# A change to a kernel

A Trainium2 kernel in Tile for eight cores. Each change is traced through the code before it is run; then its result is given, and at the end why.

## The inputs

From the reference program:

~~~python
D_MODEL = 1024
BATCH = 1
SEQ = 256
DEPTH = 2
HY_WIDTH = 768
HY_EMB = 33
HY_FFN = 64
HY_FAST_DECAY_PCT = 0.3
HY_SLOW_DECAY_PCT = 1.5
HY_TARGET = 1e-2
HEAD_DIM = 64
ATT_GROUPS = ((128, 1), (512, 4), (2048, 16))
HEADS_PER_GROUP = 4
N_HEADS = HEADS_PER_GROUP * len(ATT_GROUPS)
ATT_WIDTH = N_HEADS * HEAD_DIM
ATT_OUT = HEADS_PER_GROUP * HEAD_DIM
ROPE_THETA = 10000.0
N_BRANCHES = 2
IN_SPLITS = (3 * HY_WIDTH, ATT_WIDTH, ATT_WIDTH, ATT_WIDTH, D_MODEL, D_MODEL)
IN_COLS = sum(IN_SPLITS)
N_EXPERTS = 16
N_GROUPS = 4
EXPERTS_PER_GROUP = N_EXPERTS // N_GROUPS
TOP_K = 2
D_EXPERT = 512
NORM_EPS = 1e-6
MASK_VALUE = -1e30
kernel_name = "hybrid_hyena_dilated_attn_grouped_moe_encoder"
_drawn_inputs = setup_float32
def setup_float32(seed: int = 0) -> dict:
    key = jax.random.key(0)
    ks = iter(jax.random.split(key, 32))
    def nrm(shape, scale):
        return jax.random.normal(next(ks), shape, jnp.float32) * scale
    D, E, F = D_MODEL, N_EXPERTS, D_EXPERT
    C3 = 3 * HY_WIDTH
    return {
        "x": nrm((BATCH, SEQ, D), 1.0),
        "c": nrm((BATCH, D), 1.0),
        "norm1_g": 1.0 + nrm((DEPTH, D), 0.02),
        "norm2_g": 1.0 + nrm((DEPTH, D), 0.02),
        "w_ada": nrm((DEPTH, D, 6 * D), D ** -0.5),
        "b_ada": nrm((DEPTH, 6 * D), 0.02),
        "w_in": nrm((DEPTH, D, IN_COLS), D ** -0.5),
        "w_sc": nrm((DEPTH, 3, C3), 3 ** -0.5),
        "b_sc": nrm((DEPTH, C3), 0.02),
        "hf_w1": nrm((DEPTH, HY_EMB, HY_FFN), HY_EMB ** -0.5),
        "hf_b1": nrm((DEPTH, HY_FFN), 0.1),
        "hf_w2": nrm((DEPTH, HY_FFN, HY_FFN), HY_FFN ** -0.5),
        "hf_b2": nrm((DEPTH, HY_FFN), 0.1),
        "hf_w3": nrm((DEPTH, HY_FFN, HY_FFN), HY_FFN ** -0.5),
        "hf_b3": nrm((DEPTH, HY_FFN), 0.1),
        "hf_w4": nrm((DEPTH, HY_FFN, 2 * HY_WIDTH), 0.01),
        "hf_freq": 1.0 + nrm((DEPTH, HY_FFN), 0.01),
        "hy_bias": nrm((DEPTH, HY_WIDTH), 0.5),
        "w_br_h": nrm((DEPTH, HY_WIDTH, D), HY_WIDTH ** -0.5),
        "w_br_a": nrm((DEPTH, ATT_OUT, D), ATT_OUT ** -0.5),
        "w_out": nrm((DEPTH, D, D), D ** -0.5),
        "router_w": nrm((D, E), D ** -0.5),
        "router_bias": nrm((E,), 0.01),
        "moe_w1": nrm((DEPTH, E, D, F), D ** -0.5),
        "moe_w3": nrm((DEPTH, E, D, F), D ** -0.5),
        "moe_w2": nrm((DEPTH, E, F, D), F ** -0.5),
        "final_g": 1.0 + nrm((D,), 0.02),
    }
def setup_float32(seed=0):
    import zlib
    import numpy as np
    out = dict(_drawn_inputs(seed))
    spreads = {}
    factors = {'hf_freq': 8.0, 'final_g': 2.796}
    for name, (base, spread) in spreads.items():
        noise = np.random.default_rng([zlib.crc32(name.encode()), seed]).standard_normal(out[name].shape)
        drawn = base * np.exp(spread * noise) if base else spread * noise
        out[name] = __import__('jax').numpy.asarray(drawn.astype(out[name].dtype))
    for name, factor in factors.items():
        out[name] = (out[name] * factor).astype(out[name].dtype)
    return out
def setup_inputs():
    return {k: jnp.asarray(v).astype(jnp.bfloat16) for k, v in setup_float32(0).items()}
~~~

## The kernel

This version passes the check below. Parts that the changes do not touch are left out, as marked.

~~~python
import math
import ml_dtypes
import numpy as np
import concourse.bass as bass
from concourse import mybir
F32 = mybir.dt.float32
BF = mybir.dt.bfloat16
I32 = mybir.dt.int32
ACT = mybir.ActivationFunctionType
OP = mybir.AluOpType
AX = mybir.AxisListType
ALL = ("core_a", "core_b", "hbm")
GROUPS = [list(range(8))]
L, D, HY, NL = 256, 1024, 768, 2
# ... lines 15 to 30 left out
def _tables():
# ... lines 32 to 37 left out
    scale = np.full(256, 2.0 / 512)
    scale[0] = 1.0 / 512
    idft = np.concatenate([(re * scale).T, (im * scale).T], 0)
# ... lines 41 to 47 left out
    decay = dec.reshape(2, 128, 8, 96).transpose(2, 1, 0, 3).reshape(8, 128, 192)
# ... lines 49 to 52 left out
    perm = np.zeros((128, 128))
    for h in range(2):
        for i in range(32):
            perm[h * 64 + 32 + i, h * 64 + i] = -1.0
            perm[h * 64 + i, h * 64 + 32 + i] = 1.0
# ... lines 58 to 65 left out
    eps = np.array([[e1], [1024e-6 - e1]], np.float32).reshape(2, 1)
    zl = np.zeros((128, 272), np.float32)
    zl[:33, :256] = z.T
    zl[:32, 256:] = lt
    return dict(
        idf=_f32(np.eye(128)),
        cb1=_bf(np.concatenate([np.eye(128), perm, np.full((128, 128), 1.0 / 1024)], 1)),
        cb2=_bf(np.concatenate([half(dft, 2), half(idft, 4)], 1)),
        zl=_f32(zl), decay=_f32(decay),
        kcs=_f32(np.stack([kcos, ksin], 1)), qcs=_f32(np.stack([kcos, ksin], 1) / 8.0),
        mask=_bf(mask), eps=_bf(np.repeat(eps, 128, 1)),
    )
def kernel(tc, ins, outs):
    nc = tc.nc
    tb = {k: nc.inline_tensor(v, name="tab_" + k) for k, v in _tables().items()}
    out = outs[0]
    V, S, G, PE, SY = nc.vector, nc.scalar, nc.gpsimd, nc.tensor, nc.sync
    pid = SY.partition_id()
    pid_pe = PE.partition_id()
    with (
        tc.sbuf_pool(name="wp", bufs=1) as wp,
        tc.sbuf_pool(name="cp", bufs=1) as cp,
# ... lines 88 to 92 left out
    ):
        def ps(shape=(128, 512), dt=F32):
            return pp.tile(list(shape), dt, name="bank")
        ones32 = cp.tile([32, 128], BF, name="ones32")
        wada = [wp.tile([128, 6144], BF, name="wada0", tag="wada")]
        W = []
        for i in range(NL):
            W.append(dict(
# ... lines 101 to 106 left out
                w1=wp.tile([128, 2, 8, 512], BF, name=f"w1_{i}"),
# ... lines 108 to 112 left out
            )
        moe_tiles(0)
        def gate(dma, after):
            tc.add_manual_dep(dma.ins, after.ins.name, mybir.DependencyInfo(mybir.DependencyClass.Sync, mybir.DependencyReason.DATA), reason="bulk load behind an exchange")
        def load(after, *parts):
            for d in parts:
                r = SY.dma_start(out=d[0], in_=d[1])
                if after is not None:
# ... lines 121 to 127 stand in the diff
                    r.append((W[i]["qkv"][:, :, s, g * 64:(g + 1) * 64], src[:, :, g, bass.ds((pid // 2) * 64, 64)]))
            return r
        def d_hy(i):
            win = ins["w_in"][i, :, :].rearrange("(k p) c -> p k c", p=128)
            return [(W[i]["hy"][:, :, s, :], win[:, :, bass.ds(s * 768 + pid * 96, 96)]) for s in (1, 2, 0)]
        def d_gt(i):
            win = ins["w_in"][i, :, :].rearrange("(k p) c -> p k c", p=128)
            return [(W[i]["gt"][:, :, s, :], win[:, :, bass.ds(4608 + s * 1024 + pid * 128, 128)]) for s in (1, 0)]
        def d_mix(i):
            return [
                (W[i]["bra"][:], ins["w_br_a"][i, :, :].rearrange("(j p) m -> p j m", p=64)),
                (W[i]["brh"][:], ins["w_br_h"][i, :, :].rearrange("(r p) m -> p r m", p=96)),
                (W[i]["out"][:], ins["w_out"][i, :, :]),
            ]
        def d_w(i, nm, e):
            if nm == "w2":
                return (W[i]["w2"][:, e], ins["moe_w2"][i, e, :, :].rearrange("(c p) d -> p c d", p=128))
            return (W[i][nm][:, e], ins["moe_" + nm][i, e, :, :].rearrange("(k p) f -> p k f", p=128))
        cb = cp.tile([128, 1], BF, name="cb")
# ... lines 147 to 190 stand in the diff
        mod = [cp.tile([128, 48], F32, name=f"mod{i}") for i in range(NL)]
        badaT = cp.tile([128, 96], F32, name="badaT")
        def ada_mm(i, lo, hi):
            n = hi - lo
            p = ps((128, n, 2))
# ... lines 196 to 213 stand in the diff
        xT = cp.tile([128, 8, 32], F32, name="xT")
        px = ps((128, 8, 32), BF)
# ... lines 216 to 222 stand in the diff
        kcs = cp.tile([128, 2, 256], F32, name="kcs")
        qcs = cp.tile([128, 2, 128], F32, name="qcs")
        mask = cp.tile([128, 3, 256], BF, name="mask")
        w4 = cp.tile([128, 2, 96], BF, name="w4")
        decay = cp.tile([128, 2, 96], F32, name="decay")
        hyb = cp.tile([1, 2, 96], BF, name="hyb")
# ... lines 229 to 238 stand in the diff
        pt = ps((128, 69), BF)
        vec = cp.tile([128, 69], F32, name="vec")
        def vecs():
            PE.transpose(pt[:], rows[:], ident[0:69, 0:69])
            V.tensor_copy(vec[:], pt[:])
        n1g = [vec[:, 1 + 8 * i:9 + 8 * i] for i in range(2)]
        n2g = [vec[:, 21 + 8 * i:29 + 8 * i] for i in range(2)]
        fg = vec[:, 37:45]
        fil = {}
# ... lines 248 to 256 stand in the diff
        def filter_stage(n):
            p = ps((128, 256))
            if n == 0:
# ... lines 260 to 273 stand in the diff
            for c in range(2):
                PE.matmul(p[:, c, :], h[i * 64:(i + 1) * 64, c * 128:(c + 1) * 128], w4[i * 64:(i + 1) * 64].rearrange("p s c -> p (s c)"), start=True, stop=True)
            kk = tp.tile([128, 2, 2, 96], F32, name="kk", tag="ma")
            V.tensor_tensor(kk[:], p[:].rearrange("p h (s c) -> p h s c", s=2), decay[:].unsqueeze(2).to_broadcast([128, 2, 2, 96]), OP.mult)
            V.memset(kk[0:1, 0, 1, :], 0.0)
            V.tensor_tensor(kk[0:1, 0, 0, :], kk[0:1, 0, 0, :], hyb[0:1, i, :], OP.add)
            kp = tp.tile([128, 2, 96], BF, name="kp")
            km = tp.tile([128, 2, 96], BF, name="km")
            V.tensor_tensor(kp[:], kk[:, :, 0, :], kk[:, :, 1, :], OP.add)
            V.tensor_tensor(km[:], kk[:, :, 0, :], kk[:, :, 1, :], OP.subtract)
            pk = ps((128, 5, 96))
            for w in range(4):
                for c in range(2):
                    PE.matmul(pk[:, w, :], dft[:, c, w * 128:(w + 1) * 128], (kp if w < 2 else km)[:, c, :], start=c == 0, stop=c == 1)
            for c in range(2):
                PE.matmul(pk[0:1, 4, :], dft[:, c, 256:257], kp[:, c, :], start=c == 0, stop=c == 1)
            KA = cp.tile([128, 4, 96], F32, name=f"KA{i}")
            KB = cp.tile([128, 4, 96], F32, name=f"KB{i}")
            S.copy(KA[:, 0:2, :], pk[:, 0:2, :])
            S.copy(KA[:, 2:4, :], pk[:, 0:2, :])
            V.tensor_copy(KB[:, 2:4, :], pk[:, 2:4, :])
            V.tensor_copy(KA[0:1, 2, :], pk[0:1, 4, :])
            V.memset(KB[0:1, 2, :], 0.0)
            V.tensor_scalar(KB[:, 0:2, :], KB[:, 2:4, :], -1.0, None, OP.mult)
            fil[i] = (KA, KB)
        rwf = cp.tile([128, 8, 16], F32, name="rwf")
        rbf = cp.tile([32, 16], F32, name="rbf")
        def bc8(v):
            return v.unsqueeze(2).to_broadcast([128, 8, 32])
        gain = {}
        def make_gain(i, n):
            g = cp.tile([128, 8], F32, name=f"gain{i}{n}")
# ... lines 306 to 331 stand in the diff
                PE.matmul(pss[:], ones, sq[:, k, :], start=False, stop=k == 7)
            std = tp.tile([128, 32], F32, name="ms")
# ... lines 334 to 365 stand in the diff
            if evn[0] % 2:
                return S.activation(o, i_, ACT.Identity, scale=g)
            return V.tensor_scalar(o, i_, g, None, OP.mult)
        def mixer(i, hT):
            w = W[i]
            hoff = (pid_pe % 2) * 4
            def proj(lhs, m, half=False):
                n = 128 if half else 256
                p = ps((128, n))
                for k in range(8):
                    r = hT[:, bass.ds(hoff, 4), k, :] if half else hT[:, :, k, :]
                    PE.matmul(p[0:m, :], lhs(k), r, start=k == 0, stop=k == 7)
                return p
            def rope_mul(p, m, n, cs, nm):
                t1 = tp.tile([128, n], BF, name="t1" + nm)
                t2 = tp.tile([128, n], BF, name="t2" + nm)
                V.tensor_tensor(t1[0:m], p[0:m, :], cs[0:m, 0, :], OP.mult)
                V.tensor_tensor(t2[0:m], p[0:m, :], cs[0:m, 1, :], OP.mult)
                return t1, t2
            def rope_mm(t, m, n, name):
                p2 = ps((128, n))
                PE.matmul(p2[0:m, :], ident[0:m, 0:m], t[0][0:m], start=True, stop=False)
                PE.matmul(p2[0:m, :], perm[0:m, 0:m], t[1][0:m], start=False, stop=True)
                o = ap.tile([m, n], BF, name=name)
                S.copy(o[:], p2[0:m, :])
                return o
            def conv(s):
                p = proj(lambda k: w["hy"][:, k, s, :], 96)
                us = tp.tile([96, 256], F32, name=f"u{s}")
                col = lambda t: vec[0:96, 45 + i * 9 + t * 3 + s:46 + i * 9 + t * 3 + s]
                S.activation(us[:], p[0:96, :], ACT.Identity, bias=vec[0:96, 63 + i * 3 + s:64 + i * 3 + s], scale=col(1))
                def taps():
                    V.scalar_tensor_tensor(us[:, 1:256], p[0:96, 0:255], col(0), us[:, 1:256], OP.mult, OP.add)
                    V.scalar_tensor_tensor(us[:, 0:255], p[0:96, 1:256], col(2), us[:, 0:255], OP.mult, OP.add)
# ... lines 400 to 419 stand in the diff
            for c in range(2):
                PE.transpose(pz[:, c, :], zv[:, c * 128:(c + 1) * 128], ident[0:96, 0:96])
            zt = tp.tile([128, 2, 96], BF, name="zt")
            V.tensor_copy(zt[:], pz[:])
            tkb = rope_mul(pkb, 64, 256, kcs, "kb")
            tqb = rope_mul(pqb, 64, 128, qcs, "qb")
            ka = rope_mm(tka, 128, 256, "ka")
            qa = rope_mm(tqa, 128, 128, "qa")
            pv = ps((128, 2, 192))
            v = tp.tile([128, 2, 192], BF, name="v")
            for c in range(2):
                for k in range(8):
                    PE.matmul(pv[:, c, :], hC[:, k, c * 128:(c + 1) * 128], w["qkv"][:, k, 2, :], start=k == 0, stop=k == 7)
# ... lines 433 to 440 stand in the diff
                for c in range(2):
                    PE.matmul(pf[:, f, :], dft[:, c, f * 128:(f + 1) * 128], zt[:, c, :], start=c == 0, stop=c == 1)
            KA, KB = fil[i]
            m1 = tp.tile([128, 4, 96], BF, name="m1")
            V.tensor_tensor(m1[:], pf[:], KA[:], OP.mult)
            sa = ps((128, 2, 256))
            sb_ = ps((128, 256))
            for g in (0, 2, 1):
# ... lines 449 to 451 left out
                PE.matmul(o, ident, mask[:, g, :], start=True, stop=False)
                PE.matmul(o, q_, k_, start=False, stop=True)
            x0, taps0 = conv(0)
            mx = tp.tile([128, 2], F32, name="mx")
            V.tensor_reduce(mx[:, 0:1], sa[:].rearrange("p g k -> p (g k)"), AX.X, OP.max)
            V.tensor_reduce(mx[:, 1:2], sb_[:], AX.X, OP.max)
            nmx = tp.tile([128, 1], F32, name="nmx")
            V.tensor_scalar(nmx[:], mx[:, 0:1], mx[:, 1:2], -1.0, OP.max, OP.mult)
            m2 = tp.tile([128, 4, 96], BF, name="m2")
            V.tensor_tensor(m2[:, 0:2, :], pf[:, 2:4, :], KB[:, 0:2, :], OP.mult)
            V.tensor_tensor(m2[:, 2:4, :], pf[:, 0:2, :], KB[:, 2:4, :], OP.mult)
            P = tp.tile([128, 6, 128], BF, name="P")
            den = tp.tile([128, 2], F32, name="den")
            S.activation(P[:, 0:4, :].rearrange("p g k -> p (g k)"), sa[:].rearrange("p g k -> p (g k)"), ACT.Exp, bias=nmx[:], accum_out=den[:, 0:1])
            S.activation(P[:, 4:6, :].rearrange("p g k -> p (g k)"), sb_[:], ACT.Exp, bias=nmx[:], accum_out=den[:, 1:2])
            py = ps((96, 256))
            for n, m_ in enumerate((m1, m2)):
                for f in range(4):
                    PE.matmul(py[:], m_[:, f, :], idft[:, f, :], start=n == 0 and f == 0, stop=n == 1 and f == 3)
            taps0()
            rden = tp.tile([128, 1], F32, name="rden")
            V.tensor_scalar(rden[:], den[:, 0:1], den[:, 1:2], 1e-30, OP.add, OP.max)
            V.reciprocal(rden[:], rden[:])
# ... lines 475 to 481 stand in the diff
                o = pt0[:, g, :] if g < 4 else pt1[:, g - 4, :]
                PE.matmul(o, P[:, g, :], dg[:], start=True, stop=True)
            PT = tp.tile([128, 6, 128], BF, name="PT")
# ... lines 485 to 498 stand in the diff
                    PE.matmul(po[:], v[:, c, g * 64:(g + 1) * 64], PT[:, n * 2 + c, :], start=n == 0 and c == 0, stop=n == 2 and c == 1)
            ya = tp.tile([64, 128], BF, name="ya")
# ... lines 501 to 523 stand in the diff
            mh = tp.tile([128, 256], F32, name="mh")
            V.tensor_tensor(mh[:], ph[:], sg0[:], OP.mult)
            pa = ps((128, 256))
            for j in range(4):
                PE.matmul(pa[:], w["bra"][:, j, :], yaa[:, 2 * j:2 * j + 2, :], start=j == 0, stop=j == 3)
            ma = tp.tile([128, 256], F32, name="ma")
            V.tensor_tensor(ma[:], pa[:], sg1[:], OP.mult)
            mT = tp.tile([128, 256], BF, name="mT")
            V.tensor_tensor(mT[:], mh[:], ma[:], OP.add)
            part = ap.tile([128, 8, 8, 32], BF, name="part")
# ... lines 534 to 541 stand in the diff
                PE.matmul(pl[:], hf[:, k, :], rwf[:, k, :], start=k == 0, stop=k == 7)
            return pl
        def router(pl):
            t4 = lambda n, s=(32, 16): tp.tile(list(s), F32, name=n)
            sc = t4("r_sc")
            S.activation(sc[:], pl[:], ACT.Tanh, scale=0.5)
            V.tensor_scalar(sc[:], sc[:], 0.5, 0.5, OP.mult, OP.add)
            bi = t4("r_bi")
            V.tensor_tensor(bi[:], sc[:], rbf[:], OP.add)
            b4 = bi[:].rearrange("t (g e) -> t g e", g=4)
            mi = b4.unsqueeze(3).to_broadcast([32, 4, 4, 4])
            mj = b4.unsqueeze(2).to_broadcast([32, 4, 4, 4])
# ... lines 554 to 558 left out
            V.tensor_tensor(ge[:], ge[:], lt4.unsqueeze(1).to_broadcast([32, 4, 4, 4]), OP.mult)
            V.tensor_tensor(gt[:], gt[:], ge[:], OP.max)
            rk = t4("r_rk")
            V.tensor_reduce(rk[:].rearrange("t (g e) -> t g e", g=4).unsqueeze(3), gt[:], AX.X, OP.add)
# ... lines 563 to 565 left out
            V.tensor_tensor(sb2[:], sel[:], bi[:], OP.mult)
            gs = t4("r_gs", (32, 4))
            V.tensor_reduce(gs[:].unsqueeze(2), sb2[:].rearrange("t (g e) -> t g e", g=4), AX.X, OP.add)
            gi = gs[:].unsqueeze(2).to_broadcast([32, 4, 4])
            gj = gs[:].unsqueeze(1).to_broadcast([32, 4, 4])
# ... lines 571 to 574 left out
            V.tensor_tensor(g2[:], g2[:], lt4, OP.mult)
            V.tensor_tensor(g1[:], g1[:], g2[:], OP.max)
            gr = t4("r_gr", (32, 4))
            V.tensor_reduce(gr[:].unsqueeze(2), g1[:], AX.X, OP.add)
            V.tensor_scalar(gr[:], gr[:], 0.5, None, OP.is_lt)
            V.tensor_tensor(sel[:].rearrange("t (g e) -> t g e", g=4), sel[:].rearrange("t (g e) -> t g e", g=4), gr[:].unsqueeze(2).to_broadcast([32, 4, 4]), OP.mult)
            V.tensor_tensor(sel[:], sel[:], sc[:], OP.mult)
            sm = t4("r_sm", (32, 1))
            V.tensor_reduce(sm[:], sel[:], AX.X, OP.add)
            V.reciprocal(sm[:], sm[:])
            V.tensor_scalar(sel[:], sel[:], sm[:], None, OP.mult)
            dgt = tp.tile([32, 16, 32], BF, name="r_dg")
            V.tensor_tensor(dgt[:], sel[:].unsqueeze(2).to_broadcast([32, 16, 32]), ident[0:32, 0:32].unsqueeze(1).to_broadcast([32, 16, 32]), OP.mult)
# ... lines 588 to 605 stand in the diff
                    for k in range(8):
                        PE.matmul(p[:, n, :], w[nm][:, e, k, f * 128:(f + 1) * 128], hT[:, :, k, :], start=k == 0, stop=k == 7)
                return p
# ... lines 609 to 626 stand in the diff
            terms = [(e, f) for e in range(2) for f in range(4)]
            def down(k, p, ts):
                for e, f in ts:
                    PE.matmul(p[:], w["w2"][:, e, f, k * 128:(k + 1) * 128], aT[:, e, f, :], start=(e, f) == (0, 0), stop=(e, f) == (1, 3))
            bk = [ps((128, 256)) for _ in range(3)]
            for k in range(3):
                down(k, bk[k], terms[:7])
# ... lines 634 to 700 stand in the diff
        pyo = ps((32, 8, 128), BF)
        for k in range(8):
            PE.transpose(pyo[:, k, :], yb[:, k, :], ident)
        yo = ap.tile([32, 1024], BF, name="yo", tag="hC")
        S.copy(yo[:], pyo[:].rearrange("t k p -> t (k p)"))
        yall = wp.tile([32, 8, 1024], BF, name="yall", tag="w1_0")
        with tc.collective(replica_groups=GROUPS, shared_outs=[yall[:]], sems=1) as cc:
            (sem,) = cc.sems
            inc = cc.remote_dma_broadcast_einops(yall[:], yo[:], remote_sem=sem, repeat="R p f -> S p R f")
            cc.wait_inc(sem, inc, acquire=[yall[:]])
        SY.dma_start(out=out[0, :, :].rearrange("(r t) d -> t r d", r=8), in_=yall[:])
~~~

## The check

Each version is built for the chip and then run in the instruction-level simulator with its race detector on. The run must end, and the outputs must be finite and agree with the reference within bounds. A version can fail by a data race, a semaphore race, a deadlock, NaN or inf, wrong values, a read of memory that it has not written, or a refusal by the build. The simulator fills memory that was never written with NaN and refuses most reads of bytes that still belong to an earlier tile. Tile gives a tile its slot at its first write; tiles of one tag take their slots in the order in which the code first writes them, while other ready work may be reordered; a deadlock over slots is found when the kernel is built.

## Change 1, to the kernel above

~~~diff
--- before.py
+++ after.py
@@ -121,7 +121,7 @@
                     gate(r, after)
         def d_qkv(i):
             r = []
-            for s in range(3):
+            for s in (1, 0, 2):
                 base = 2304 + s * 768
                 src = ins["w_in"][i, :, base:base + 768].rearrange("(k p) (g c) -> p k g c", p=128, g=3)
                 for g in range(3):
@@ -147,44 +147,44 @@
         SY.dma_start(out=cb[:], in_=ins["c"][0, :].unsqueeze(1))
         xrow = ap.tile([32, 1024], BF, name="xrow", tag="part")
         S.dma_start(out=xrow[:], in_=ins["x"][0, :, :])
+        cb1 = cp.tile([128, 3, 128], BF, name="cb1")
+        SY.dma_start(out=cb1[:], in_=tb["cb1"][:, :].rearrange("p (a b) -> p a b", a=3))
+        ident, perm, ones = cb1[:, 0, :], cb1[:, 1, :], cb1[:, 2, :]
         SY.dma_start(out=wada[0][:, 0:2048], in_=ins["w_ada"][0, :, 0:2048])
         one1 = cp.tile([1, 1], F32, name="one1")
         tdum = cp.tile([1, 1], F32, name="tdum")
         V.memset(one1[:], 1.0)
         def table(f):
-            S.activation(tdum[:], one1[:], f)
+            return S.activation(tdum[:], one1[:], f)
         table(ACT.Silu)
-        cb1 = cp.tile([128, 3, 128], BF, name="cb1")
-        SY.dma_start(out=cb1[:], in_=tb["cb1"][:, :].rearrange("p (a b) -> p a b", a=3))
-        ident, perm, ones = cb1[:, 0, :], cb1[:, 1, :], cb1[:, 2, :]
         rows = cp.tile([69, 128], BF, name="rows")
         V.memset(rows[:], 0.0)
         V.memset(ones32[:], 1.0)
+        hw2 = cp.tile([128, 2, 128], BF, name="hw2")
+        V.memset(hw2[:], 0.0)
         wz = cp.tile([128, 512], BF, name="wz")
         V.memset(wz[:], 1.0)
         wbank = pw.tile([128, 512], F32, name="wbank")
         def warm(n):
             for _ in range(n):
                 PE.matmul(wbank[:], wz[:, 0:128], wz[:], start=True, stop=True)
-        hw2 = cp.tile([128, 2, 128], BF, name="hw2")
-        V.memset(hw2[:], 0.0)
+        epsl = cp.tile([2, 128], BF, name="epsl")
+        G.dma_start(out=epsl[:], in_=tb["eps"][:, :])
         bada = cp.tile([96, 128], BF, name="bada")
         G.dma_start(out=bada[:], in_=ins["b_ada"][:, :].rearrange("l (k p) -> (l k) p", p=128))
-        epsl = cp.tile([2, 128], BF, name="epsl")
-        G.dma_start(out=epsl[:], in_=tb["eps"][:, :])
         G.dma_start(out=rows[1:17, :], in_=ins["norm1_g"][:, :].rearrange("l (k p) -> (l k) p", p=128))
         hfw1 = cp.tile([33, 2, 64], BF, name="hfw1")
         G.dma_start(out=hfw1[:], in_=ins["hf_w1"][:, :, :].rearrange("l d f -> d l f"))
         zl = cp.tile([128, 272], F32, name="zl")
-        SY.dma_start(out=zl[:], in_=tb["zl"][:, :])
+        G.dma_start(out=zl[:], in_=tb["zl"][:, :])
         zT, ltm = zl[0:33, 0:256], zl[0:32, 256:272]
-        for n, nm in enumerate(("hf_b1", "hf_b2", "hf_b3", "hf_freq")):
-            (G if n < 2 else S).dma_start(out=rows[17 + n:18 + n, :], in_=ins[nm][:, :].rearrange("l f -> (l f)").unsqueeze(0))
-        SY.dma_start(out=rows[45:63, 0:96], in_=ins["w_sc"][:, :, :].rearrange("l t (s c) -> (l t s) c", c=768)[:, bass.ds(pid * 96, 96)])
-        SY.dma_start(out=rows[63:69, 0:96], in_=ins["b_sc"][:, :].rearrange("l (s c) -> (l s) c", c=768)[:, bass.ds(pid * 96, 96)])
-        load(None, *d_hy(0))
+        hy0 = d_hy(0)
+        load(None, *hy0[:2])
         csl = cp.tile([128, 1], F32, name="csl")
         S.activation(csl[:], cb[:], ACT.Silu)
+        table(ACT.Sqrt)
+        for n, nm in enumerate(("hf_b1", "hf_freq")):
+            G.dma_start(out=rows[17 + 3 * n:18 + 3 * n, :], in_=ins[nm][:, :].rearrange("l f -> (l f)").unsqueeze(0))
         chl = cp.tile([128, 2], BF, name="chl")
         V.tensor_copy(chl[:, 0:1], csl[:])
         V.tensor_tensor(chl[:, 1:2], csl[:], chl[:, 0:1], OP.subtract)
@@ -196,18 +196,11 @@
             for m in range(n):
                 PE.matmul(p[:, m, :], wada[i][:, (lo + m) * 128:(lo + m + 1) * 128], chl[:], start=True, stop=True)
             sb = cp.tile([128, n], F32, name=f"ada_s{i}{lo}")
-            last = V.tensor_reduce(sb[:].unsqueeze(2), p[:], AX.X, OP.add)
+            V.tensor_reduce(sb[:].unsqueeze(2), p[:], AX.X, OP.add)
             rv = cp.tile([128, 8, n], F32, name=f"ada_r{i}{lo}")
-            with tc.collective(replica_groups=GROUPS, shared_outs=[rv[:]], sems=1) as cc:
-                (sem,) = cc.sems
-                inc = cc.remote_dma_broadcast_einops(rv[:], sb[:], remote_sem=sem, repeat="R p f -> S p R f")
-                cc.wait_inc(sem, inc, acquire=[rv[:]])
-            return rv, last
-        S.dma_start(out=rows[21:37, :], in_=ins["norm2_g"][:, :].rearrange("l (k p) -> (l k) p", p=128))
-        S.dma_start(out=rows[37:45, :], in_=ins["final_g"][:].rearrange("(k p) -> k p", p=128))
-        for n, nm in enumerate(("hf_w2", "hf_w3")):
-            for l in range(2):
-                S.dma_start(out=hw2[l * 64:(l + 1) * 64, n, l * 64:(l + 1) * 64], in_=ins[nm][l, :, :])
+            return sb, rv
+        def send(cc, sem, dst, src):
+            return cc.remote_dma_broadcast_einops(dst, src, remote_sem=sem, repeat="R p f -> S p R f")
         def ada_fin(rv, i, lo, hi):
             V.tensor_reduce(mod[i][:, lo:hi].unsqueeze(2), rv[:].rearrange("p r m -> p m r"), AX.X, OP.add)
             V.tensor_tensor(mod[i][:, lo:hi], mod[i][:, lo:hi], badaT[:, i * 48 + lo:i * 48 + hi], OP.add)
@@ -216,7 +209,11 @@
         for k in range(8):
             PE.transpose(px[:, k, :], xrow[:, k * 128:(k + 1) * 128], ident[0:32, 0:32])
         V.tensor_copy(xT[:], px[:])
-        rv0, g1dep = ada_mm(0, 0, 16)
+        sb0, rv0 = ada_mm(0, 0, 16)
+        with tc.collective(replica_groups=GROUPS, shared_outs=[rv0[:]], sems=1) as cc:
+            (sem,) = cc.sems
+            inc = send(cc, sem, rv0[:], sb0[:])
+            cc.wait_inc(sem, inc, acquire=[rv0[:]])
         cb2 = cp.tile([128, 2048], BF, name="cb2")
         dft = cb2[:, 0:1024].rearrange("p (h w) -> p h w", h=2)
         idft = cb2[:, 1024:2048].rearrange("p (h w) -> p h w", h=4)
@@ -229,10 +226,6 @@
         idf = cp.tile([128, 128], F32, name="idf")
         rwb = cp.tile([128, 8, 16], BF, name="rwb")
         rbb = cp.tile([32, 16], BF, name="rbb")
-        load(g1dep,
-             (w4[:], ins["hf_w4"][:, :, :].rearrange("l d (s c) -> (l d) s c", s=2)[:, :, bass.ds(pid * 96, 96)]),
-             (decay[:].rearrange("p h c -> p (h c)"), tb["decay"][bass.ds(pid, 1), :, :].rearrange("o p f -> (o p) f")),
-             *d_qkv(0)[:2])
         pb = ps((128, 96), BF)
         PE.transpose(pb[:], bada[:], ident[0:96, 0:96])
         V.tensor_copy(badaT[:], pb[:])
@@ -248,9 +241,9 @@
         fs = {}
         def filter_setup():
             w1f = cp.tile([33, 128], F32, name="w1f")
-            V.tensor_copy(w1f[:], hfw1[:].rearrange("d l f -> d (l f)"))
+            S.copy(w1f[:], hfw1[:].rearrange("d l f -> d (l f)"))
             w23f = cp.tile([128, 2, 128], F32, name="w23f")
-            V.tensor_copy(w23f[:], hw2[:])
+            S.copy(w23f[:], hw2[:])
             fr = cp.tile([128, 1], F32, name="fr")
             V.tensor_scalar(fr[:], vec[:, 20:21], 1.0 / (2 * math.pi), None, OP.mult)
             fs.update(w1f=w1f, w23f=w23f, fr=fr)
@@ -260,14 +253,15 @@
                 PE.matmul(p[:], fs["w1f"][:], zT, start=True, stop=True)
             else:
                 PE.matmul(p[:], fs["w23f"][:, n - 1, :], fs["h"][:], start=True, stop=True)
-            y = tp.tile([128, 256], F32, name="fy", tag="u0")
+            y = tp.tile([128, 256], F32, name="fy", tag="mh")
             V.tensor_scalar(y[:], p[:], vec[:, 17 + n:18 + n], fs["fr"][:], OP.add, OP.mult)
-            r = tp.tile([128, 256], F32, name="fr_r", tag="u1")
+            r = tp.tile([128, 256], F32, name="fr_r", tag="th1")
             V.tensor_scalar(r[:], y[:], 12582912.0, 12582912.0, OP.add, OP.subtract)
-            V.tensor_tensor(y[:], y[:], r[:], OP.subtract)
-            h = tp.tile([128, 256], F32 if n < 2 else BF, name=f"fh{n}", tag=("u2", "th0", "fh")[n])
+            dep = V.tensor_tensor(y[:], y[:], r[:], OP.subtract)
+            h = tp.tile([128, 256], F32 if n < 2 else BF, name=f"fh{n}", tag=("th0", "mth0", "fh")[n])
             S.activation(h[:], y[:], ACT.Sin, scale=6.283185)
             fs["h"] = h
+            return dep
         def filter_fin(i):
             h = fs["h"]
             p = ps((128, 2, 192))
@@ -306,26 +300,9 @@
             off = 24 * n
             V.scalar_tensor_tensor(g[:], mod[i][:, off + 8:off + 16], 1.0, (n1g if n == 0 else n2g)[i], OP.add, OP.mult)
             gain[i, n] = g
-        def rstd_of_x():
-            sq = tp.tile([128, 8, 32], BF, name="sq")
-            S.activation(sq[:], xT[:], ACT.Square)
-            pss = ps((128, 32))
-            PE.matmul(pss[:], epsl[:], ones[0:2, 0:32], start=True, stop=False)
-            for k in range(8):
-                PE.matmul(pss[:], ones, sq[:, k, :], start=False, stop=k == 7)
-            rstd = tp.tile([128, 32], F32, name="rstd")
-            V.tensor_scalar(rstd[:].bitcast(I32), pss[:].bitcast(I32), -0.5, 1595932665.0, OP.mult, OP.add)
-            nt = tp.tile([128, 32], F32, name="nt")
-            for c0, c1 in ((0.703952253, 0.703952253 * 2.38924456), (0.5, 1.5)):
-                V.scalar_tensor_tensor(nt[:], rstd[:], -c0, rstd[:], OP.mult, OP.mult)
-                V.tensor_tensor(nt[:], nt[:], pss[:], OP.mult)
-                V.scalar_tensor_tensor(rstd[:], nt[:], c1, rstd[:], OP.add, OP.mult)
-            return rstd
-        def norm(xp, G8):
+        def rstd_of(xp):
             sq = tp.tile([128, 8, 32], BF, name="sq")
             S.activation(sq[:], xp, ACT.Square)
-            xg = tp.tile([128, 8, 32], F32, name="xg")
-            V.tensor_tensor(xg[:], xp, bc8(G8), OP.mult)
             pss = ps((128, 32))
             PE.matmul(pss[:], epsl[:], ones[0:2, 0:32], start=True, stop=False)
             for k in range(8):
@@ -334,32 +311,43 @@
             S.activation(std[:], pss[:], ACT.Sqrt)
             rstd = tp.tile([128, 32], F32, name="rstd")
             V.reciprocal(rstd[:], std[:])
+            return rstd
+        def norm(xp, G8):
+            xg = tp.tile([128, 8, 32], F32, name="xg")
+            V.tensor_tensor(xg[:], xp, bc8(G8), OP.mult)
+            rstd = rstd_of(xp)
             hn = tp.tile([128, 8, 32], F32, name="hn")
             V.tensor_tensor(hn[:], xg[:], rstd[:].unsqueeze(1).to_broadcast([128, 8, 32]), OP.mult)
             return hn
         def gather_h(i, n, hn):
             hb = tp.tile([128, 8, 32], BF, name="hb")
             sh = mod[i][:, 24 * n:24 * n + 8]
-            last = V.tensor_tensor(hb[:], hn[:], bc8(sh), OP.add)
+            V.tensor_tensor(hb[:], hn[:], bc8(sh), OP.add)
             hT = ap.tile([128, 8, 8, 32], BF, name="hT")
             with tc.collective(replica_groups=GROUPS, shared_outs=[hT[:]], sems=1) as cc:
                 (sem,) = cc.sems
                 inc = cc.remote_dma_broadcast_einops(hT[:].rearrange("p r k t -> p r (k t)"), hb[:].rearrange("p k t -> p (k t)"), remote_sem=sem, repeat="R p f -> S p R f")
                 cc.wait_inc(sem, inc, acquire=[hT[:]])
-            return hT, sh, last
-        def reduce_x(part):
+            return hT, sh
+        def reduce_x(part, ada=None, first=False):
             rv = ap.tile([128, 8, 256], BF, name="rv")
-            with tc.collective(replica_groups=GROUPS, shared_outs=[rv[:]], sems=1) as cc:
-                (sem,) = cc.sems
+            with tc.collective(replica_groups=GROUPS, shared_outs=[rv[:]] + ([ada[1][:]] if ada else []), sems=2) as cc:
+                sem, sem2 = cc.sems
+                if ada and first:
+                    inc2 = send(cc, sem2, ada[1][:], ada[0][:])
                 inc = cc.remote_dma_broadcast_einops(rv[:], part[:].rearrange("p s k t -> p s (k t)"), remote_sem=sem, rearrange="R p S f -> S p R f")
+                if ada and not first:
+                    inc2 = send(cc, sem2, ada[1][:], ada[0][:])
                 cc.wait_inc(sem, inc, acquire=[rv[:]])
-            table(ACT.Sqrt)
+                if ada:
+                    cc.wait_inc(sem2, inc2, acquire=[ada[1][:]])
+            dep = table(ACT.Sqrt)
             p = ps((128, 256))
             PE.matmul(p[:], idf[:], xT[:].rearrange("p k t -> p (k t)"), start=True, stop=False)
             warm(4)
             for r in range(8):
                 PE.matmul(p[:], ident, rv[:, r, :], start=False, stop=r == 7)
-            return p[:].rearrange("p (k t) -> p k t", k=8)
+            return p[:].rearrange("p (k t) -> p k t", k=8), dep
         evn = [0]
         def evac(o, i_, g):
             evn[0] += 1
@@ -400,20 +388,20 @@
                 return us, taps
             u1, taps1 = conv(1)
             u2, taps2 = conv(2)
+            if i == 0:
+                filter_stage(2)
             hC = ap.tile([128, 8, 256], BF, name="hC")
             G.tensor_copy(hC[:].rearrange("p k (r t) -> p k r t", r=8), hT[:].rearrange("p r k t -> p k r t"))
             taps1()
             taps2()
             zv = tp.tile([96, 256], BF, name="zv")
             V.tensor_tensor(zv[:], u1[:], u2[:], OP.mult)
-            if i == 0:
-                filter_stage(1)
             pka = proj(lambda k: w["qkv"][:, k, 1, 0:128], 128)
             tka = rope_mul(pka, 128, 256, kcs, "ka")
             pqa = proj(lambda k: w["qkv"][:, k, 0, 0:128], 128, True)
             tqa = rope_mul(pqa, 128, 128, qcs, "qa")
             if i == 0:
-                filter_stage(2)
+                filter_fin(0)
             pkb = proj(lambda k: w["qkv"][:, k, 1, 128:192], 64)
             pqb = proj(lambda k: w["qkv"][:, k, 0, 128:192], 64, True)
             pz = ps((128, 2, 96), BF)
@@ -433,8 +421,6 @@
             S.copy(v[:], pv[:])
             kb = rope_mm(tkb, 64, 256, "kb")
             qb = rope_mm(tqb, 64, 128, "qb")
-            if i == 0:
-                filter_fin(0)
             table(ACT.Exp)
             pf = ps((128, 4, 96))
             for f in range(4):
@@ -475,7 +461,7 @@
             dg = tp.tile([128, 128], BF, name="dg")
             V.tensor_scalar(dg[:], ident, rden[:], None, OP.mult)
             yh = tp.tile([96, 256], BF, name="yh")
-            lasth = V.tensor_tensor(yh[:], py[:], x0[:], OP.mult)
+            V.tensor_tensor(yh[:], py[:], x0[:], OP.mult)
             pt0 = ps((128, 4, 128))
             pt1 = ps((128, 2, 128))
             for g in range(6):
@@ -485,14 +471,15 @@
             S.copy(PT[:, 0:4, :], pt0[:])
             V.tensor_copy(PT[:, 4:6, :], pt1[:])
             if i == 0:
-                rvb, _ = ada_mm(0, 16, 24)
+                ada = ada_mm(0, 16, 24)
             def gates_mm(s):
                 p = proj(lambda k: w["gt"][:, k, s, :], 128)
                 th = tp.tile([128, 256], F32, name=f"th{s}")
                 return p, th
             def sigm(p, th):
-                S.activation(th[:], p[:], ACT.Tanh, scale=0.5)
+                r = S.activation(th[:], p[:], ACT.Tanh, scale=0.5)
                 V.tensor_scalar(th[:], th[:], 0.5, 0.5, OP.mult, OP.add)
+                return r
             po = ps((64, 128))
             for n, g in enumerate((0, 2, 1)):
                 for c in range(2):
@@ -501,23 +488,29 @@
             S.copy(ya[:], po[:])
             yha = ap.tile([96, 8, 256], BF, name="yha")
             yaa = ap.tile([64, 8, 128], BF, name="yaa")
-            with tc.collective(replica_groups=GROUPS, shared_outs=[yha[:], yaa[:]], sems=2) as cc:
-                s0, s1 = cc.sems
-                i1 = cc.remote_dma_broadcast_einops(yha[:], yh[:], remote_sem=s1, repeat="R p f -> S p R f")
-                i0 = cc.remote_dma_broadcast_einops(yaa[:], ya[:], remote_sem=s0, repeat="R p f -> S p R f")
+            outs_ = [yha[:], yaa[:]] + ([ada[1][:]] if i == 0 else [])
+            with tc.collective(replica_groups=GROUPS, shared_outs=outs_, sems=3) as cc:
+                s0, s1, s2 = cc.sems
+                i1 = send(cc, s1, yha[:], yh[:])
+                if i == 0:
+                    i2 = send(cc, s2, ada[1][:], ada[0][:])
+                i0 = send(cc, s0, yaa[:], ya[:])
                 cc.wait_inc(s1, i1, acquire=[yha[:]])
+                if i == 0:
+                    cc.wait_inc(s2, i2, acquire=[ada[1][:]])
                 cc.wait_inc(s0, i0, acquire=[yaa[:]])
             pg0, sg0 = gates_mm(0)
-            sigm(pg0, sg0)
+            sent = sigm(pg0, sg0)
             pg1, sg1 = gates_mm(1)
             sigm(pg1, sg1)
+            warm(2)
             if i == 0:
-                load(lasth, *d_mix(0), d_ada(24, 48))
-                ada_fin(rvb, 0, 16, 24)
+                load(sent, *d_mix(0), d_ada(24, 48))
                 V.tensor_copy(rwf[:], rwb[:])
                 V.tensor_copy(rbf[:], rbb[:])
+                ada_fin(ada[1], 0, 16, 24)
             else:
-                load(lasth, d_w(1, "w1", 1))
+                load(sent, d_w(1, "w1", 1))
             ph = ps((128, 256))
             for r in range(8):
                 PE.matmul(ph[:], w["brh"][:, r, :], yha[:, r, :], start=r == 0, stop=r == 7)
@@ -534,8 +527,8 @@
             for k in range(8):
                 p = ps((128, 256))
                 PE.matmul(p[:], w["out"][:, k * 128:(k + 1) * 128], mT[:], start=True, stop=True)
-                last = evac(part[:, :, k, :], p[:].rearrange("p (s t) -> p s t", s=8), mod[i][:, 16 + k:17 + k])
-            return part, last
+                evac(part[:, :, k, :], p[:].rearrange("p (s t) -> p s t", s=8), mod[i][:, 16 + k:17 + k])
+            return part
         def router_mm(hf):
             pl = ps((32, 16))
             for k in range(8):
@@ -588,18 +581,17 @@
             pg = ps((128, 512))
             PE.matmul(pg[:], ones32[:], dgt[:].rearrange("t e u -> t (e u)"), start=True, stop=True)
             gb = tp.tile([128, 8, 64], BF, name="r_gb")
-            last = V.tensor_copy(gb[:].rearrange("p s f -> p (s f)"), pg[:])
+            V.tensor_copy(gb[:].rearrange("p s f -> p (s f)"), pg[:])
             gr_ = ap.tile([128, 8, 64], BF, name="gates")
             with tc.collective(replica_groups=GROUPS, shared_outs=[gr_[:]], sems=1) as cc:
                 (sem,) = cc.sems
                 inc = cc.remote_dma_broadcast_einops(gr_[:], gb[:], remote_sem=sem, rearrange="R p S f -> S p R f")
                 cc.wait_inc(sem, inc, acquire=[gr_[:]])
-            return gr_[:].rearrange("p r (e t) -> p r e t", e=2), last
+            return gr_[:].rearrange("p r (e t) -> p r e t", e=2)
         def moe(i, hT, hf):
             w = W[i]
             aT = ap.tile([128, 2, 4, 256], BF, name="aT")
-            pend = []
-            gates = None
+            gates = ada = None
             def up(e, f):
                 p = ps((128, 2, 256))
                 for n, nm in enumerate(("w1", "w3")):
@@ -609,18 +601,21 @@
             def act(e, f, p):
                 th = tp.tile([128, 256], F32, name="mth", tag=("mth0", "u0", "u1", "u2")[(e * 4 + f) % 4])
                 S.activation(th[:], p[:, 0, :], ACT.Silu)
-                V.tensor_tensor(th[:], th[:], p[:, 1, :], OP.mult)
-                return V.tensor_tensor(aT[:, e, f, :].rearrange("p (r t) -> p r t", r=8), th[:].rearrange("p (r t) -> p r t", r=8), gates[:, :, e, :], OP.mult)
+                r = V.tensor_tensor(th[:], th[:], p[:, 1, :], OP.mult)
+                V.tensor_tensor(aT[:, e, f, :].rearrange("p (r t) -> p r t", r=8), th[:].rearrange("p (r t) -> p r t", r=8), gates[:, :, e, :], OP.mult)
+                return r
             pl = router_mm(hf)
             for e in range(2):
                 for f in range(4):
                     p = up(e, f)
                     if gates is None:
-                        gates, gdep = router(pl)
+                        gates = router(pl)
+                        gdep = act(e, f, p)
                         if i == 0:
                             wada.append(wp.tile([128, 6144], BF, name="wada1", tag="wada"))
                             load(gdep, d_w(0, "w3", 1), d_w(0, "w2", 0), d_w(0, "w2", 1), (wada[1][:], ins["w_ada"][1, :, :]))
-                    act(e, f, p)
+                    else:
+                        act(e, f, p)
                     if i == 0 and e == 0 and f == 3:
                         filter_fin(1)
             part = ap.tile([128, 8, 8, 32], BF, name="part")
@@ -634,67 +629,83 @@
             for k in range(8):
                 p = bk[k] if k < 3 else ps((128, 256))
                 down(k, p, terms[7:] if k < 3 else terms)
-                last = evac(part[:, :, k, :], p[:].rearrange("p (s t) -> p s t", s=8), mod[i][:, 40 + k:41 + k])
+                evac(part[:, :, k, :], p[:].rearrange("p (s t) -> p s t", s=8), mod[i][:, 40 + k:41 + k])
                 if i == 0 and k == 3:
-                    rvb, adep = ada_mm(1, 0, 48)
-                    load(adep, *d_hy(1), *d_qkv(1)[:3])
-            if i == 0:
-                ada_fin(rvb, 1, 0, 48)
-                make_gain(1, 0)
-                make_gain(1, 1)
-            return part, last
+                    ada = ada_mm(1, 0, 48)
+            return part, ada
         def d_ada(lo, hi):
             return (wada[0][:, lo * 128:hi * 128], ins["w_ada"][0, :, lo * 128:hi * 128])
         def d_half(i, nm, e, f):
             return (W[i][nm][:, e, :, f * 256:(f + 1) * 256], ins["moe_" + nm][i, e, :, f * 256:(f + 1) * 256].rearrange("(k p) f -> p k f", p=128))
-        rstd0 = rstd_of_x()
+        rstd0 = rstd_of(xT[:])
+        warm(4)
         xn = tp.tile([128, 8, 32], F32, name="xg")
-        V.tensor_tensor(xn[:], xT[:], rstd0[:].unsqueeze(1).to_broadcast([128, 8, 32]), OP.mult)
+        g1dep = V.tensor_tensor(xn[:], xT[:], rstd0[:].unsqueeze(1).to_broadcast([128, 8, 32]), OP.mult)
+        qkv0 = d_qkv(0)
+        load(g1dep, hy0[2], *qkv0[:1],
+             (rows[45:63, 0:96], ins["w_sc"][:, :, :].rearrange("l t (s c) -> (l t s) c", c=768)[:, bass.ds(pid * 96, 96)]),
+             (rows[63:69, 0:96], ins["b_sc"][:, :].rearrange("l (s c) -> (l s) c", c=768)[:, bass.ds(pid * 96, 96)]))
+        for n, nm in ((1, "hf_b2"), (2, "hf_b3")):
+            S.dma_start(out=rows[17 + n:18 + n, :], in_=ins[nm][:, :].rearrange("l f -> (l f)").unsqueeze(0))
+        S.dma_start(out=rows[21:37, :], in_=ins["norm2_g"][:, :].rearrange("l (k p) -> (l k) p", p=128))
+        S.dma_start(out=rows[37:45, :], in_=ins["final_g"][:].rearrange("(k p) -> k p", p=128))
         vecs()
         ada_fin(rv0, 0, 0, 16)
         make_gain(0, 0)
         hn = tp.tile([128, 8, 32], F32, name="hn")
         V.tensor_tensor(hn[:], xn[:], bc8(gain[0, 0][:]), OP.mult)
-        hT, _, hdep = gather_h(0, 0, hn)
+        hT, _ = gather_h(0, 0, hn)
+        for n, nm in enumerate(("hf_w2", "hf_w3")):
+            for l in range(2):
+                S.dma_start(out=hw2[l * 64:(l + 1) * 64, n, l * 64:(l + 1) * 64], in_=ins[nm][l, :, :])
+        filter_setup()
+        hdep = filter_stage(0)
         load(hdep, (kcs[:], tb["kcs"][:, :, :]),
              (qcs[:], tb["qcs"][:, :, bass.ds((pid % 2) * 128, 128)]),
-             *d_qkv(0)[2:],
+             *qkv0[1:6],
+             (w4[:], ins["hf_w4"][:, :, :].rearrange("l d (s c) -> (l d) s c", s=2)[:, :, bass.ds(pid * 96, 96)]),
+             (decay[:].rearrange("p h c -> p (h c)"), tb["decay"][bass.ds(pid, 1), :, :].rearrange("o p f -> (o p) f")),
+             (hyb[:], ins["hy_bias"][:, bass.ds(pid * 96, 96)].unsqueeze(0)),
              (cb2[:], tb["cb2"][:, :]),
-             (hyb[:], ins["hy_bias"][:, bass.ds(pid * 96, 96)].unsqueeze(0)),
+             *qkv0[6:],
              (mask[:], tb["mask"][bass.ds((pid % 2) * 128, 128), :, :]),
              d_ada(16, 24), *d_gt(0),
              (rwb[:], ins["router_w"][:, :].rearrange("(k p) e -> p k e", p=128)),
              (rbb[:], ins["router_bias"][:].unsqueeze(0).to_broadcast([32, 16])),
              (idf[:], tb["idf"][:, :]))
-        filter_setup()
-        filter_stage(0)
+        warm(5)
+        filter_stage(1)
         for i in range(NL):
             if i > 0:
                 hn = norm(xp, gain[i, 0][:])
-                hT, _, hdep = gather_h(i, 0, hn)
-                V.tensor_copy(xT[:], xp)
+                hT, _ = gather_h(i, 0, hn)
+                hdep = V.tensor_copy(xT[:], xp)
                 load(hdep, *d_gt(1), *d_mix(1), d_w(1, "w1", 0), d_w(1, "w3", 0))
-                warm(3)
-            part, pdep = mixer(i, hT)
+                warm(6)
+            part = mixer(i, hT)
+            ada = ada_mm(0, 24, 48) if i == 0 else None
+            xp, pdep = reduce_x(part, ada)
             load(pdep, *([d_w(0, "w1", 0), d_half(0, "w3", 0, 0)] if i == 0 else [d_w(1, "w3", 1)]))
             if i == 0:
-                rvb, _ = ada_mm(0, 24, 48)
-            xp = reduce_x(part)
-            if i == 0:
-                ada_fin(rvb, 0, 24, 48)
+                ada_fin(ada[1], 0, 24, 48)
                 make_gain(0, 1)
             hn = norm(xp, gain[i, 1][:])
-            hT, sh, hdep = gather_h(i, 1, hn)
+            hT, sh = gather_h(i, 1, hn)
             table(ACT.Silu)
             hf = tp.tile([128, 8, 32], F32, name="hf")
             V.tensor_tensor(hf[:], hn[:], bc8(sh), OP.add)
-            V.tensor_copy(xT[:], xp)
+            hdep = V.tensor_copy(xT[:], xp)
             load(hdep, *([d_half(0, "w3", 0, 1), d_w(0, "w1", 1)] if i == 0 else [d_w(1, "w2", 0), d_w(1, "w2", 1)]))
-            part, pdep = moe(i, hT, hf)
+            part, ada = moe(i, hT, hf)
+            if i == 0:
+                load(None, *d_hy(1), *d_qkv(1)[:3])
+            xp, pdep = reduce_x(part, ada, True)
             if i == 0:
                 moe_tiles(1)
                 load(pdep, *d_qkv(1)[3:])
-            xp = reduce_x(part)
+                ada_fin(ada[1], 1, 0, 48)
+                make_gain(1, 0)
+                make_gain(1, 1)
         hn = norm(xp, fg)
         yb = tp.tile([128, 8, 32], BF, name="yb")
         V.tensor_copy(yb[:], hn[:])
~~~

### Trace

1. The diff by hunk.
 - `d_qkv`: order of s becomes (1, 0, 2).
 - Setup: `cb1`, `hw2`, `epsl` move; `zl` goes to `G`; `rows` writes are split; `table` returns its instruction; `table(ACT.Sqrt)` added.
 - `ada_mm` returns `sb, rv` with no exchange; `send` added; norm2, final_g and `hw2` DMAs leave.
 - `rv0` gets its own exchange; the load of `w4`, `decay`, qkv leaves.
 - Filter: copies go to `S`; tags become mh, th1, th0, mth0, fh; `dep` returned.
 - `rstd_of` replaces the Newton form; `gather_h` returns two values; `reduce_x` takes `ada`, `first`, two semaphores.
 - Mixer: `filter_stage(2)` and `filter_fin(0)` move earlier; ada rides in a three-semaphore exchange; load gate is `sent`.
 - Router and moe: return shapes and `gdep` change; layer-1 loads move out.
 - Main: loads, filter stages, `ada_fin` and gains move.

2. Does every qkv and hy part still arrive? `d_qkv` yields 9 entries: indices 0 to 2 are s=1, 3 to 5 s=0, 6 to 8 s=2. Layer 0 loads `*qkv0[:1]`, `*qkv0[1:6]`, `*qkv0[6:]`, that is 1+5+3 = 9. Layer 1 loads `[:3]` and `[3:]`, also 9. `hy0[:2]` plus `hy0[2]` gives three. All precede the mixer's projections in code order.

3. Who fills `rows` before `vecs()`? The memset covers all 69. Rows 1:17 come on `G`. `rows[17 + 3 * n:18 + 3 * n, :]` gives 17 (hf_b1) and 20 (hf_freq). The loop `((1, "hf_b2"), (2, "hf_b3"))` gives 18 and 19. Then 21:37, 37:45, 45:63, 63:69 are written, and `vecs()` stands below them. Readers use columns `17 + n` and 20, which match. No row is lost.

4. Can the gate on rows 45:69 close a circle? They wait for `g1dep`, the product of `xT` and `rstd0`. Those need `xrow`, `epsl`, `cb1`; `xrow` is an `S` DMA, `epsl` a `G` DMA, `cb1` an early `SY` DMA. None needs `vec`. `vecs()` comes after `g1dep` in code, so the vector queue does not turn it round.

5. `hw2`: the zero memset precedes the four block DMAs, which now stand after `gather_h` but before `filter_setup()`, whose `S.copy(w23f[:], hw2[:])` reads them. The copies are SBUF to SBUF with a widening, which ScalarE may do. `cb1` is now set before any use of `ident`.

6. `hdep = filter_stage(0)`: it needs `w1f`, `zT` (loaded by `G`), `vec`, `fs["fr"]`. It needs nothing from the gated list (kcs onward). The gate cannot wait on itself. `w4`, `decay`, `hyb`, `cb2` are read first in `filter_fin(0)`, inside the mixer, after that list.

7. Filter tags, taking one slot each as the hard case. Stage 0: y in mh, r in th1, h in th0. Stage 1: y and r follow in mh and th1 once the Sin and subtraction of stage 0 have read them; its matmul reads th0 and writes mth0. Stage 2 reads mth0 and writes fh. Does a later owner come too early? `mh`, `th0`, `th1` of the mixer are written in the gate section, after all three stages, and `mth0` in moe. The old u0, u1, u2 use is gone, so `conv` is not held up. All are [128, 256] F32, so no slot grows; fh keeps its own tag until `filter_fin(1)`.

8. Banks around the moved filter. At `filter_stage(2)` the two conv banks still await `taps1` and `taps2`, and the stage adds a third. Its bank is released by its own `V.tensor_scalar`, which needs no tap. The number of `pp` buffers is in lines left out, but the later `pf, sa, sb_` and conv bank already hold four at once. At `filter_fin(0)` pka and pqa were consumed by `rope_mul`, so p and pk add two with no older holder waiting behind them.

9. The ada exchanges. The cp tiles are `ada_r00`, `ada_r016`, `ada_r024`, `ada_r10`, all distinct. In the mixer `i2` goes to `s2` and `cc.wait_inc(s2, i2, acquire=[ada[1][:]])` waits on it alone; `s1` and `s0` have their own send and wait. In `reduce_x`, `inc2` is set under `first` or under `not first`, exactly one when ada is given, and waited on `sem2`. No two sends of one exchange share a counter. `ada_fin` follows each: 16:24 before `mod` columns 16 to 23 serve `evac`, 24:48 before `make_gain(0, 1)`, all 48 before `make_gain(1, 0)`.

10. For i = 1 `s2` and `sem2` are declared and never incremented or waited on. A wait that never completes would need a `wait_inc`, and both stand under `if`. Whether the builder objects to an idle semaphore is not shown, and the Trainium skill does not say; that remains a small doubt.

11. `reduce_x` returns `dep = table(ACT.Sqrt)`, which reads only `one1`. Even if it runs before the exchange ends, only the timing of `load(pdep, ...)` changes. The data dependencies of `w1`, `w3` tiles still order their matmuls. `table` writes the same `tdum` on one engine, under Tile's tracking.

12. `sent` is the Tanh of gate 0, needing `gt`, loaded earlier on `SY`. The gated `d_mix(0)` is used after it. `ada_mm(0, 24, 48)` comes after the mixer, behind `d_ada(24, 48)`. The second `wada` tile takes the slot only after those reads.

13. `act` in moe: `gates = router(pl)` precedes the first `act`, so the closure sees an access pattern. `gdep` is the product with `p[:, 1, :]`; `up(0, 0)` needs w1 e0 and the first w3 half, both loaded earlier on `SY`. The w3 e1 and w2 loads behind it serve later matmuls only.

14. Layer-1 `d_hy(1)` with `load(None, ...)` writes after layer 0's mixer reads in code, so any shared slot is released by them. `moe_tiles(1)` only precedes the layer-1 MoE loads, and `yall` is unchanged.

15. Is `rstd_of` numerically sound? It squares, sums with `ones` = 1/1024 and `epsl`, then Sqrt and `V.reciprocal`, as `norm` did. The skill gives sqrt at most 58 ULP over [1,2), harmless here. `xn * gain` equals the normalised product. Operands on `S` and `V` read PSUM legally.

16. Return shapes: `gather_h` two, `mixer` one, `moe` two, `reduce_x` two; every caller unpacks so. No old name such as `rvb` or `adep` is read in the printed lines.

17. Weighing: no fault is found. The riskiest new access is the `ada[1]` receive in the shared exchanges, closed by its own `wait_inc(sem2, inc2, ...)` or `wait_inc(s2, i2, ...)`. The remaining doubt is the idle semaphore and the unseen pool sizes. The forecast is that the version passes.

Verdict before the run: it passes the check (chance of passing: 82 in 100).

### Result

The version passed the check.

## Why change 1 passed

A near version deadlocked:

~~~text
concourse.bass_interp.DeadlockException: Deadlock detected!
Tile fr_r_355 (needed by I-356, InstTensorScalarPtr from kernel.py::259) is waiting for a slot of tag 'u1' of pool 'tp' (bufs=1); all of that tag's slots are held by u1_338.
If the tiles on a line above must be live at the same time, raise bufs= for their tag or give some of them another tag.
Core 0, ins I-357, InstTensorTensor from kernel.py::260 deadlocked waiting for instruction I-356, InstTensorScalarPtr from kernel.py::259 to complete in instruction I-357
Core 0, ins I-359, InstActivation from kernel.py::262 deadlocked waiting for instruction I-357, InstTensorTensor from kernel.py::260 to complete in instruction I-359
[cut]
~~~

From that version to this one:

~~~diff
--- before.py
+++ after.py
@@ -254,10 +254,10 @@
             else:
                 PE.matmul(p[:], fs["w23f"][:, n - 1, :], fs["h"][:], start=True, stop=True)
-            y = tp.tile([128, 256], F32, name="fy", tag="u0")
+            y = tp.tile([128, 256], F32, name="fy", tag="mh")
             V.tensor_scalar(y[:], p[:], vec[:, 17 + n:18 + n], fs["fr"][:], OP.add, OP.mult)
-            r = tp.tile([128, 256], F32, name="fr_r", tag="u1")
+            r = tp.tile([128, 256], F32, name="fr_r", tag="th1")
             V.tensor_scalar(r[:], y[:], 12582912.0, 12582912.0, OP.add, OP.subtract)
             dep = V.tensor_tensor(y[:], y[:], r[:], OP.subtract)
-            h = tp.tile([128, 256], F32 if n < 2 else BF, name=f"fh{n}", tag=("u2", "th0", "fh")[n])
+            h = tp.tile([128, 256], F32 if n < 2 else BF, name=f"fh{n}", tag=("th0", "mth0", "fh")[n])
             S.activation(h[:], y[:], ACT.Sin, scale=6.283185)
             fs["h"] = h
~~~

The place most likely to break is `filter_stage(2)`, moved between `u2, taps2 = conv(2)` and `taps1()`. At that point the conv tile `u1` is live: `conv(1)` has written it, and its last readers, `taps1()` and the `zv` product, come later in the code. They run on VectorE, as the stage's arithmetic does.

The near version kept `tag="u1"` for `fr_r`. Its message says that `fr_r_355` waits for the tag's one slot (`bufs=1`), held by `u1_338`. Its subtraction and `InstActivation` then wait in turn. Likely the taps and `zv` stand behind that stalled work on VectorE, so `u1_338` is never released; the cut part of the message does not show this. The deciding rule, one slot per tag here, comes from the message.

This version writes `tag="th1"` for `fr_r`, `tag="mh"` for `fy`, and `("th0", "mth0", "fh")` for the results. The mixer's own tiles under `mh`, `th0` and `th1` are first written in the gate section or later, and the `mth0` tile in `moe`, all after the third stage. The earlier filter tiles in those slots are released by the stages themselves. In the kernel before the change, the stages stood outside the span in which `u1` was live, so the old `u1` tag of `fr_r` did no harm there.

On a chip. No chip run of this version is shown, and a pass in the simulator leaves that open.

The trace in hindsight. The forecast was right. Step 7 decided it: it moved through the new tags and placed the mixer's uses of `mh`, `th0`, `th1` after all three stages. It noted that the u tags are gone, but not that a live `u1` would stall the stage itself, and step 17 ranked the `ada[1]` receive as the riskiest access instead. No conclusion is false here, but one clause of step 7 is: the stage's matmul writes only a PSUM bank, and the Sin on ScalarE writes the `mth0` tile. The result settles the doubts of steps 8, 10 and 17 for this build: the unseen `pp` size suffices, and a semaphore left idle at i = 1 is accepted. Step 8 leaned on left-out pool lines, and step 14 on unseen weight tags.

To carry over. When a helper that takes scratch tiles is moved between a tile's first write and its last read, check whether any scratch tag is that tile's tag; with `bufs=1` and the remaining readers later on the same engine, the helper can wait for a slot that those readers must free.
